# A change to a kernel

A Trainium2 kernel in Tile. Each change is traced through the code before it is run; then its result is given, and at the end why.

## The inputs

From the reference program:

~~~python
D_MODEL = 1024
BATCH = 1
SEQ = 256
DEPTH = 2
MEM_LEN = 256
HEAD_DIM = D_MODEL // 16
H_NA = 6
H_DIL = 6
H_MEM = 4
W_NA = H_NA * HEAD_DIM
W_DIL = H_DIL * HEAD_DIM
W_MEM = H_MEM * HEAD_DIM
MIX_WIDTH = W_NA + W_DIL + W_MEM
IN_WIDTH = 3 * W_NA + 3 * W_DIL + W_MEM
GRID_W = 64
NA_KH = 8
NA_KW = 16
NA_QROWS = 2
RPB_H = 2 * NA_KH - 1
RPB_W = 2 * NA_KW - 1
DIL_CFG = ((128, 1), (512, 4), (2048, 16))
DIL_QBLOCK = 128
ROPE_THETA = 10000.0
D_FF = 2816
N_EXPERTS = 8
TOP_K = 2
D_FF_EXPERT = 3584
MOE_BLOCK = 256
N_DENSE = (DEPTH + 1) // 2
N_MOE = DEPTH // 2
RMS_EPS = 1e-6
NEG_INF = -1e30
kernel_name = "hybrid_na_dilated_mem_moe_encoder"
_drawn_inputs = setup_inputs
def setup_inputs(seed: int = 0) -> dict:
    key = jax.random.key(seed)
    ks = jax.random.split(key, 24)
    f32 = jnp.float32
    def nrm(k, shape, scale):
        return jax.random.normal(k, shape, f32) * scale
    def gain(k, shape):
        return 1.0 + 0.05 * jax.random.normal(k, shape, f32)
    return {
        "x": nrm(ks[0], (BATCH, SEQ, D_MODEL), 1.0),
        "mem": nrm(ks[1], (BATCH, MEM_LEN, D_MODEL), 1.0),
        "g_attn": gain(ks[2], (DEPTH, D_MODEL)),
        "w_in": nrm(ks[3], (DEPTH, D_MODEL, IN_WIDTH), D_MODEL ** -0.5),
        "g_qk_na": gain(ks[4], (DEPTH, 2, HEAD_DIM)),
        "rpb_na": nrm(ks[5], (DEPTH, H_NA, RPB_H, RPB_W), 0.1),
        "g_qk_dil": gain(ks[6], (DEPTH, 2, HEAD_DIM)),
        "g_mem": gain(ks[7], (DEPTH, D_MODEL)),
        "w_mem_kv": nrm(ks[8], (DEPTH, D_MODEL, 2 * W_MEM), D_MODEL ** -0.5),
        "g_qk_mem": gain(ks[9], (DEPTH, 2, HEAD_DIM)),
        "g_out": gain(ks[10], (DEPTH, MIX_WIDTH)),
        "w_out": nrm(ks[11], (DEPTH, MIX_WIDTH, D_MODEL), MIX_WIDTH ** -0.5),
        "g_ffn": gain(ks[12], (DEPTH, D_MODEL)),
        "w_gate_dense": nrm(ks[13], (N_DENSE, D_MODEL, D_FF), D_MODEL ** -0.5),
        "w_up_dense": nrm(ks[14], (N_DENSE, D_MODEL, D_FF), D_MODEL ** -0.5),
        "w_down_dense": nrm(ks[15], (N_DENSE, D_FF, D_MODEL), D_FF ** -0.5),
        "w_router": nrm(ks[16], (N_MOE, D_MODEL, N_EXPERTS), D_MODEL ** -0.5),
        "w_gate_moe": nrm(ks[17], (N_MOE, N_EXPERTS, D_MODEL, D_FF_EXPERT), D_MODEL ** -0.5),
        "w_up_moe": nrm(ks[18], (N_MOE, N_EXPERTS, D_MODEL, D_FF_EXPERT), D_MODEL ** -0.5),
        "w_down_moe": nrm(ks[19], (N_MOE, N_EXPERTS, D_FF_EXPERT, D_MODEL), D_FF_EXPERT ** -0.5),
    }
def setup_inputs(seed=0):
    import zlib
    import numpy as np
    out = dict(_drawn_inputs(seed))
    spreads = {}
    factors = {}
    for name, (base, spread) in spreads.items():
        noise = np.random.default_rng([zlib.crc32(name.encode()), seed]).standard_normal(out[name].shape)
        drawn = base * np.exp(spread * noise) if base else spread * noise
        out[name] = __import__('jax').numpy.asarray(drawn.astype(out[name].dtype))
    for name, factor in factors.items():
        out[name] = (out[name] * factor).astype(out[name].dtype)
    return out
~~~

## The kernel

This version passes the check below. Parts that the changes do not touch are left out, as marked.

~~~python
import math
from contextlib import ExitStack
import concourse.bass as bass
import concourse.tile as tile
from concourse import mybir
from concourse._compat import with_exitstack
F32 = mybir.dt.float32
F32R = mybir.dt.float32r
BF16 = mybir.dt.bfloat16
I32 = mybir.dt.int32
AF = mybir.ActivationFunctionType
ALU = mybir.AluOpType
AX = mybir.AxisListType
D = 1024
T = 256
KT = D // 128
# ... lines 17 to 26 left out
DFE = 3584
# ... lines 28 to 34 left out
def encoder_kernel(ctx: ExitStack, tc: tile.TileContext, a: dict, consts: bass.AP, out: bass.AP):
    nc = tc.nc
    PSUM = bass.MemoryType.PSUM
# ... lines 38 to 48 left out
    groups = []
# ... lines 50 to 52 left out
    slots, sent = [], [None]
    raw, spl, whole, free, once = {}, {}, list(raws), [], []
    pos_ = {"dma": 0, "split": 0, "use": 0, "end": 1 << 30, "most": 1 << 30, "large": False}
    def wmat(ap, c0, n, kk=4):
        v = ap.rearrange("(k p) n -> p k n", p=128)
        return [v[:, i:i + kk, c0:c0 + n] for i in range(0, KT, kk)]
# ... lines 59 to 69 left out
    def halves(t):
        res = [t[:, :1024], t[:, 1024:]]
        joined.append((res, t))
        return res
    def give(t):
# ... lines 75 to 77 left out
        if pos_["large"]:
            for res, v in joined:
                if any(t is x for x in res) and all(any(x is y for y in free) for x in res):
                    free[:] = [y for y in free if not any(x is y for x in res)]
                    whole.append(v)
                    joined.remove((res, v))
                    break
    def fill(most=None):
        while pos_["dma"] < (most or len(groups)):
            i = pos_["dma"]
            big = i < n_dense or math.prod(groups[i].shape[1:]) > 1024
# ... lines 89 to 94 left out
            load(shaped(t, groups[i]), groups[i])
            if i < n_dense and sent:
# ... lines 97 to 99 left out
    def split_into(i, slot):
        t = raw[i]
        hi, lo = (shaped(x, groups[i]) for x in slot)
        x, xh, xl = (shaped(v, groups[i]) for v in (t, *slot))
# ... lines 104 to 107 left out
    def issue_split(engine=None):
        i = pos_["split"]
        t = raw.pop(i)
        g = groups[i]
        slot = (his[i % SPL], los[i % SPL]) if i < n_dense else slots[(i - n_dense) % len(slots)]
        hi, lo = (shaped(x, g) for x in slot)
        pieces = 2 if i < n_dense else 1
# ... lines 115 to 119 left out
        spl[i] = (hi, lo)
        pos_["split"] += 1
        if any(t is x for x in once) and pos_["dma"] + len(free) >= n_dense + ONCE:
            pass
        elif i < pos_["end"]:
            whole.append(t) if i < n_dense else give(t)
# ... lines 126 to 128 left out
    def next_group(ahead=None):
        i = pos_["use"]
        if ahead is None:
            ahead = AHEAD if i < n_dense else len(slots) - 1
        while pos_["split"] < min(len(groups), i + 1 + ahead, pos_["most"]):
            j = pos_["split"]
            if j >= n_dense and math.prod(groups[j].shape[1:]) > 1024:
                break
            issue_split()
        pos_["use"] += 1
        return spl.pop(i)
# ... lines 140 to 146 left out
    def released(i):
        whole.append(raw.pop(i)) if math.prod(groups[i].shape[1:]) > 1024 else give(raw.pop(i))
# ... lines 149 to 153 left out
    for l in range(2):
        if l == 0:
            groups += wmat(a["w_mem_kv"][0], 0, W_MEM, 4) + wmat(a["w_mem_kv"][0], W_MEM, W_MEM, 8)
        else:
            groups += wmat(a["w_mem_kv"][1], W_MEM, W_MEM, 8)
        for c0, n in proj_cols:
            groups += wmat(a["w_in"][l], c0, n, 8 if n <= 256 else 4)
        wo_v = a["w_out"][l].rearrange("(k p) n -> p k n", p=128)
        groups += [wo_v[:, 3:6, c:c + 512] for c in (0, 512)] + [wo_v[:, 6:8, :]] \
            + [wo_v[:, 0:3, c:c + 512] for c in (0, 512)]
        if l == 0:
            groups += wmat(a["w_mem_kv"][1], 0, W_MEM, 8)
            for c0 in ffn_chunks:
                groups += wmat(a["w_gate_dense"][0], c0, 256, 8) + wmat(a["w_up_dense"][0], c0, 256, 8)
            groups += wrows(a["w_down_dense"][0], 0, DFF // 128)
    n_dense = len(groups)
    def expert_groups(e, chunks, pairs=False, by_columns=False):
        wg, wu = ([v.rearrange("e (k p) n -> p (e k) n", p=128) for v in (a[nm][0, bass.ds(e, 1)],)][0]
                  for nm in ("w_gate_moe", "w_up_moe"))
        wd = a["w_down_moe"][0, bass.ds(e, 1)].rearrange("e (k p) n -> p (e k) n", p=128)
        res = []
        for i, c in enumerate(chunks):
            c0 = c * 512
            ks = range(0, KT, 2)
            order = [(w, k) for k in ks for w in (wg, wu)] if pairs else [(w, k) for w in (wg, wu) for k in ks]
            both = [w[:, k:k + 2, c0:c0 + 512] for w, k in order]
            before, this = ([wd[:, k:k + 1, :] for k in range(4 * b, 4 * b + 4)] for b in (c - 1, c))
            last = c == chunks[-1]
            if by_columns and last:
                this = [wd[:, 4 * c:4 * c + 4, k:k + 256] for k in range(0, D, 256)]
                both, before = before, both
            res += both + (before if i else []) + (this if last else [])
        return res
    def wide_groups(e, parts, by_columns=False):
        wg, wu = (a[nm][0, bass.ds(e, 1)].rearrange("e (k p) n -> p (e k) n", p=128)
                  for nm in ("w_gate_moe", "w_up_moe"))
        wd = a["w_down_moe"][0, bass.ds(e, 1)].rearrange("e (c p r) n -> p (e c) r n", p=128, r=WR)
        res = []
        for c in parts:
            res += [w[:, k:k + 1, c * WIDE:(c + 1) * WIDE] for k in range(KT) for w in (wg, wu)]
            ends = WR - 4 if by_columns and c == parts[-1] else WR
            res += [wd[:, c, r:r + 2, :] for r in range(0, ends, 2)]
            if ends < WR:
                res += [wd[:, c, ends:, k:k + 256] for k in range(0, D, 256)]
        return res
    WIDE, WR = DFE // 2, DFE // 256
    NCH = DFE // 512
    groups += expert_groups(0, list(range(NCH)))
    def mm3(ps, xs, ws, start, stop):
        (xh, xl), (wh, wl) = xs, ws
        nc.tensor.matmul(ps, xh, wh, start=start, stop=False)
        nc.tensor.matmul(ps, xh, wl, start=False, stop=False)
        return nc.tensor.matmul(ps, xl, wh, start=False, stop=stop).ins
    def rsqrt(pool, dst, src, scale, n):
        shape = [128] + (n if isinstance(n, list) else [n])
        xv, y, t = (pool.tile(shape, F32, name=f"rs_{v}{math.prod(shape)}", tag=f"rs_{v}", bufs=2) for v in "xyt")
# ... lines 210 to 216 left out
    def row_rstd(pool, dst, src):
        ss = pool.tile([128, NT, 2], F32, name="ss", bufs=2)
        for part in range(4):
            last = square(pool.tile([128, D // 2], F32, name="junk"), ss, src, part)
        rstd_of(pool, dst, ss)
        return last
# ... lines 223 to 230 left out
    def dense():
        st = ExitStack()
        with st:
            dp = st.enter_context(tc.tile_pool(name="dense", bufs=1))
            psum = st.enter_context(tc.tile_pool(name="densep", bufs=1, space=PSUM))
            cd = dp.tile([128, C_IOTA - C_MADD], F32, name="cd")
            mh1 = const.tile([128, KT, T], F32R, name="mh1", tag="m0")
            ml1 = const.tile([128, KT, T], F32R, name="ml1", tag="m1")
# ... lines 239 to 248 left out
            def bank(tag, bufs):
                return psum.tile([128, 512], F32, name=tag, tag=tag, bufs=bufs)
# ... lines 251 to 256 left out
            def transposed(src, dst_h, dst_l, gbase, l):
                for k in range(KT):
# ... lines 259 to 262 left out
                    last = nc.scalar.activation(dst_h[:, k, :], pt[:, :T], AF.Copy, scale=g)
                    nc.vector.scalar_tensor_tensor(dst_l[:, k, :], pt[:, :T], g, dst_h[:, k, :].bitcast(F32),
                                                   op0=ALU.mult, op1=ALU.subtract)
                return tc.issue_after(last.ins)
            def project(xh, xl, n, done):
                ps = [acc() for _ in range(NT)]
                kk = 0
                while kk < KT:
                    wh, wl = next_group()
                    for t in range(NT):
                        for k in range(wh.shape[1]):
                            ts = slice(t * 128, t * 128 + 128)
                            last = mm3(ps[t][:, :n], (xh[:, kk + k, ts], xl[:, kk + k, ts]),
                                       (wh[:, k, :], wl[:, k, :]), kk + k == 0, kk + k == KT - 1)
                    kk += wh.shape[1]
                for t in range(NT):
                    done(t, ps[t])
                return last
# ... lines 281 to 291 left out
            def to_heads(dst, src, c0, scale):
                pt = tr()
                for t in range(NT):
                    nc.tensor.transpose(pt[:, t * 128:(t + 1) * 128], src[:, t, c0:c0 + 128], ident)
# ... lines 296 to 299 left out
            def halves_of_heads(pool, src, c0, scale, n):
                pt = tr()
                for t in range(NT):
                    nc.tensor.transpose(pt[:, t * 128:(t + 1) * 128], src[:, t, c0:c0 + 128], ident)
                if n is None:
                    hi, lo = (pool.tile([128, T], F32R, name=f"q{i}", bufs=2) for i in "hl")
                else:
                    both = pool.tile([128, 2, T], F32R, name="kk", tag=n)
# ... lines 308 to 330 left out
            def attention_layer(l):
                with ExitStack() as sa:
                    ap = sa.enter_context(tc.tile_pool(name=f"attn{l}", bufs=1, reuse_waits="tile"))
                    wk = ap
                    u = const.tile([128, KT, 2, T], F32R, name="u", tag="u")
# ... lines 336 to 344 left out
                    if l == 0:
                        mt = ap.tile([128, NT, D], F32, name="mt", tag="bias")
                        mh = ap.tile([128, KT, T], F32R, name="mh", tag="oh")
                        ml = ap.tile([128, KT, T], F32R, name="ml", tag="ol")
# ... lines 349 to 372 left out
                    queue.dma_start(gdil, bass.AP(tensor=gd.tensor, offset=gd.offset,
# ... lines 374 to 377 left out
                    for i in range(2):
                        for par in range(2):
                            row = (l * H_NA + i * H_NA // 2) * RPB_H + NA_KH - 3 - par
                            queue.dma_start(win[i][par * 64:par * 64 + 64], bass.AP(
# ... lines 382 to 470 left out
                    def out_proj(grp, b0, banks):
                        banks, c0 = list(banks), 0
                        while c0 < D:
                            wh, wl = next_group()
# ... lines 475 to 543 left out
            def dense_ffn():
                with ExitStack() as sf:
# ... lines 546 to 556 left out
                    def turned_project(name):
                        wh, wl = next_group()
# ... lines 559 to 577 left out
                    for c0 in ffn_chunks:
# ... lines 579 to 581 left out
                        sg = turned_project("sg")
                        if c0:
                            gated(sg)
                        hc = turned_project("hc")
# ... lines 586 to 596 left out
                    for f in range(NF):
                        if f % 2 == 0:
                            wd = next_group()
                        for t in range(NT):
                            for q in range(2):
                                sl = slice(q * 512, q * 512 + 512)
# ... lines 603 to 612 left out
    def moe():
        with ExitStack() as st:
            mp = st.enter_context(tc.tile_pool(name="moe", bufs=1, reuse_waits="tile"))
            psum = st.enter_context(tc.tile_pool(name="moep", bufs=1, space=PSUM, reuse_waits="tile"))
# ... lines 617 to 625 left out
            def tr():
# ... lines 627 to 629 left out
                return psum.tile([128, 512], F32, name="tr", bufs=2)
# ... lines 631 to 677 left out
            pl = psum.tile([128, 512], F32, name="gu", bufs=2)
# ... lines 679 to 724 left out
            xs = [[v[:, 0] for v in xx], None, [v[:, 1] for v in xx]]
# ... lines 726 to 740 left out
            def gather(col, first, slot, bank, between=None):
# ... lines 742 to 747 left out
                for t in range(NT):
                    last = nc.vector.tensor_scalar(ph[:, t, :], io, at[:, t], rs[:, t:t + 1], op0=ALU.is_equal,
                                                   op1=ALU.mult)
                xh, xl = xs[slot]
                for q in range(2):
                    px = bank().rearrange("p (k c) -> p k c", k=4)
                    for k in range(4):
                        kk = q * 4 + k
# ... lines 756 to 795 left out
            for t in range(NT):
                last = nc.scalar.activation(gate[:, t, :], gate[:, t, :], AF.Exp, scale=rs[:, t:t + 1])
# ... lines 798 to 854 left out
            def small_segment(seg, w, before, after):
                col, slot, chunks, _ = seg
# ... lines 857 to 859 left out
                for q in range(2):
                    ks = slice(q * 4, q * 4 + 4)
                    nc.gpsimd.tensor_tensor(xr[:, ks, :], xs[slot][0][:, ks, :w].bitcast(F32),
                                            xs[slot][1][:, ks, :w].bitcast(F32), op=ALU.add)
                last_of_all = seg is plan[-1][0]
                rows = [cm[:, 198 + ng + j:199 + ng + j] for j in range(ng)]
                y = psum.tile([128, 2, 512], F32, name="y", bufs=1)[:, 0, :n]
                for i in range(pos_["use"], pos_["split"]):
                    spl.pop(i)
                def take_raw(many):
                    i = pos_["use"]
                    pos_["use"] += many
                    return list(range(i, i + many)), [shaped(raw[j], groups[j]) for j in range(i, i + many)]
                def gate_up(warm):
                    ps = psum.tile([128, 512], F32, name="gu", bufs=2)[:, :n]
                    for ks in ([0, 1], [2, 3], [4, 5], [6, 7]) if paired[col] else ([0, 1, 2, 3, 4, 5, 6, 7],):
                        taken, v = take_raw(len(ks))
                        half = len(ks) // 2
                        for k in ks:
                            for j in range(ng):
                                m, c0 = j * n // 512, j * n % 512
                                done = nc.tensor.matmul(ps[j * w:j * w + w, :], xr[:, k, :],
                                                 v[m * half + (k - ks[0]) // 2][:, k % 2, c0:c0 + n],
                                                 start=k == 0, stop=k == KT - 1)
                            if k % 2 and len(ks) == KT:
# ... lines 885 to 887 left out
                        if warm and ks[-1] < KT - 1:
                            busy(done.ins, 2, hg[:, 0, :T])
                    t = mp.tile([128, 512], F32, name="sg", bufs=2)[:, :n]
                    nc.scalar.copy(t, ps)
                    return t
                def turn(t):
                    nf = n // 128
                    pt = tr().rearrange("p (f c) -> p f c", f=4)[:, :nf, :]
                    for f in range(nf):
                        nc.tensor.transpose(pt[:, f, :], t[:, f * 128:(f + 1) * 128], ident)
                    s = mp.tile([128, 4, 64], F32, name="hs", tag="th", bufs=2)[:, :nf, :]
                    nc.scalar.activation(s, pt[:, :, :64], AF.Silu)
                    nc.vector.tensor_tensor(s, pt[:, :, 64:], s, op=ALU.mult)
                    return [s[:, f % nf, f // nf * w:f // nf * w + w] for f in range(4)]
                def down_columns(s):
                    for c in range(4):
                        taken, v = take_raw(1)
                        z = psum.tile([128, 512], F32, name="gu", bufs=2)[:, :256]
                        for f in range(4):
                            j = f % ng * w
                            last = nc.tensor.matmul(z[j:j + w, :], s[f], v[0][:, f, :], start=f < ng, stop=f >= 4 - ng)
                        released(taken[0])
                        finish(c, z, last.ins)
# ... lines 911 to 917 left out
                def down(s, first, last):
                    for f in range(4):
                        taken, v = take_raw(1)
                        for j in range(ng):
                            nc.tensor.matmul(y[j * w:j * w + w, :], s[f], v[0][:, 0, j * n:j * n + n],
                                             start=first and f == 0, stop=last and f == 3)
                        released(taken[0])
                s = None
                for c in chunks:
                    if last_of_all and c == chunks[-1]:
                        down(s, c == chunks[1], True)
                        take_parts()
                    t = gate_up(last_of_all and c == chunks[-1])
                    for col_, slot_, v in before[chunks.index(c):][:1]:
# ... lines 932 to 936 left out
                    if last_of_all and c == chunks[-1]:
                        combine(col, slot, cb)
                    elif s is not None:
                        down(s, c == chunks[1], False)
                    s = turn(t)
                    if c == chunks[-1]:
# ... lines 943 to 947 left out
                down(s, len(chunks) == 1, True)
                take_parts()
            def result():
                y = psum.tile([128, 2, 512], F32, name="y", bufs=1)
                return [y[:, q, :] for q in range(2)]
            def split_segment(seg, mode, before, after):
                col, slot, chunks, final = seg
# ... lines 955 to 961 left out
                if mode == "two":
                    y.append([cb() for _ in range(2)])
                def turn(hc):
                    pt = tr().rearrange("p (f c) -> p f c", f=4)
                    for f in range(4):
                        nc.tensor.transpose(pt[:, f, :], hc[:, f * 128:(f + 1) * 128], ident)
                    th = mp.tile([128, 4, 128], F32R, name="th", bufs=2)
                    tl = mp.tile([128, 4, 128], F32R, name="tl", bufs=2)
                    nc.scalar.activation(th, pt, AF.Copy)
                    nc.vector.tensor_tensor(tl, pt, th.bitcast(F32), op=ALU.subtract)
                    return th, tl
                def gate_up():
                    hcs = [mp.tile([128, 512], F32, name="sg", bufs=2) for _ in tiles]
                    ps = {}
                    def part(m, kg, i, w):
                        if i == 0 and kg == 0:
                            ps[m] = [psum.tile([128, 512], F32, name="gu", bufs=2) for _ in tiles]
                        x = xs[tiles[i]]
                        for k in range(2):
                            kk = kg * 2 + k
                            mm3(ps[m][i], (x[0][:, kk, :], x[1][:, kk, :]), (w[0][:, k, :], w[1][:, k, :]),
                                kk == 0, kk == KT - 1)
                        if kg == 3 and m == 0:
                            nc.scalar.activation(hcs[i], ps[m][i], AF.Silu)
                        elif kg == 3:
                            nc.vector.tensor_tensor(hcs[i], ps[m][i], hcs[i], op=ALU.mult)
                    if mode == "two":
                        for kg in range(4):
                            w = next_group()
                            for i in range(2):
                                part(0, kg, i, w)
                        ws = [next_group(len(slots) - 1 - kg) for kg in range(4)]
                        for i in range(2):
                            for kg in range(4):
                                part(1, kg, i, ws[kg])
                            if len(chunks) == 1:
                                hcs[i] = turn(hcs[i])
                    else:
                        for gi in range(8):
                            m, kg = (gi % 2, gi // 2) if paired[col] else (gi // 4, gi % 4)
                            part(m, kg, 0, next_group())
                    return hcs
                def down(ths, first, last):
                    for f in range(4):
                        wh, wl = next_group()
                        for i, (th, tl) in enumerate(ths):
                            for q in range(2):
                                sl = slice(q * 512, q * 512 + 512)
                                mm3(y[i][q], (th[:, f, :], tl[:, f, :]), (wh[:, 0, sl], wl[:, 0, sl]),
                                    first and f == 0, last and f == 3)
                ths = None
                for c in chunks:
                    if last_of_all and c == chunks[-1]:
                        down(ths, c == chunks[1], True)
                        take(y[0])
                    hcs = gate_up()
                    for col_, slot_, v in before[chunks.index(c):][:1]:
# ... lines 1019 to 1023 left out
                    if last_of_all and c == chunks[-1]:
                        combine(col, slot, bank)
                    elif ths is not None:
                        down(ths, c == chunks[1], False)
                    ths = hcs if mode == "two" and len(chunks) == 1 else [turn(hc) for hc in hcs]
                    if c == chunks[-1]:
                        for g in after:
                            gather(*g, bank)
                if last_of_all:
                    for c in range(4):
                        wh, wl = next_group()
                        zc = psum.tile([128, 512], F32, name="gu", bufs=2)[:, :256]
                        (th, tl), = ths
                        for f in range(4):
                            last = mm3(zc, (th[:, f, :], tl[:, f, :]), (wh[:, f, :], wl[:, f, :]), f == 0, f == 3)
                        finish(c, zc, last)
                    return
                down(ths, len(chunks) == 1, True)
                for i in reversed(range(len(tiles))):
                    v = y[i]
                    if col == 1:
                        for q in range(2):
                            if chunks[0] == 0:
                                nc.vector.tensor_copy(yacc[i][:, q, :], y[i][q])
                            else:
                                nc.vector.tensor_tensor(yacc[i][:, q, :], y[i][q], yacc[i][:, q, :], op=ALU.add)
                        v = [yacc[i][:, q, :] for q in range(2)]
                    if i and col != 1:
                        take(v, spare(slot))
                        combine(col, other, bank, spare(slot))
                    elif final and not i and col:
                        take(v)
                if final and col == 1 and mode == "one":
                    nc.vector.memset(yacc[1], 0.0)
            def woven():
                pos_["large"] = True
                for i in range(pos_["use"], pos_["split"]):
                    if i in raw:
                        released(i)
                loaded = pos_["dma"]
                few = [7, 6, 5, 3, 4]
                heavy = groups[n_dense:n_dense + 24 * NCH] + [g for c in every for g in expert_groups(ids[0], [c])]
                assert pos_["use"] == n_dense
                small = [g for e in few for g in wide_groups(ids[e - 1], [0, 1], e == few[-1])]
                order = "H" * (loaded - pos_["use"])
                n_h, n_s, due = len(order), 0, 0.0
                while n_h < len(heavy):
                    due += 0.3 if n_h < 24 * NCH else 2.1
                    order += "H"
                    n_h += 1
                    while due >= 1.0:
                        order += "S"
                        n_s += 1
                        due -= 1.0
                order += "S" * (len(small) - n_s)
                del groups[pos_["use"]:]
                streams = {"H": iter(heavy), "S": iter(small)}
                groups.extend(next(streams[v]) for v in order)
                base = pos_["use"]
                at = [base + i for i, v in enumerate(order) if v == "H"]
                n_split, n_used = [pos_["split"] - base], [0]
                ready = dict(spl)
                def split_next():
                    i = n_split[0]
                    pos_["split"] = at[i]
                    hi, lo = split_into(at[i], slots[(at[0] - n_dense + i) % len(slots)])
                    ready[at[i]] = hi, lo
                    n_split[0] += 1
                def take_heavy():
                    i = pos_["use"]
                    assert order[i - base] == "H"
                    while i not in ready:
                        split_next()
                    pos_["use"] += 1
                    return ready.pop(i)
                def take_small():
                    i = pos_["use"]
                    assert order[i - base] == "S"
                    pos_["use"] += 1
# ... lines 1103 to 1109 stand in the diff
                jobs = []
                give(mp.tile([128, 1024], F32, name="room", tag="yl"))
                fill()
                def later_combine(col, slot, of):
                    jobs.extend(lambda q=q, t=t: combine(col, slot, tr, of, [(q, t)]) for q in range(2) for t in range(NT))
                def flush():
                    while jobs:
                        jobs.pop(0)()
                def large_one(col, slot, after):
                    x, ths = xs[slot], None
                    def turn(hc):
                        pt = tr().rearrange("p (f c) -> p f c", f=4)
                        for f in range(4):
                            nc.tensor.transpose(pt[:, f, :], hc[:, f * 128:(f + 1) * 128], ident)
                        th = mp.tile([128, 4, 128], F32R, name="th", bufs=2)
                        tl = mp.tile([128, 4, 128], F32R, name="tl", bufs=2)
                        nc.scalar.activation(th, pt, AF.Copy)
                        nc.vector.tensor_tensor(tl, pt, th.bitcast(F32), op=ALU.subtract)
                        return th, tl
                    for c in [*every, NCH]:
                        if c < NCH:
                            hc = mp.tile([128, 512], F32, name="sg", bufs=2)
                            for v in range(2):
# ... lines 1133 to 1139 stand in the diff
                                    n_used[0] += 1
                                if v:
                                    nc.vector.tensor_tensor(hc, gu[v], hc, op=ALU.mult)
                                else:
                                    nc.scalar.activation(hc, gu[v], AF.Silu)
                            if c == 1:
                                jobs.append(lambda: turn_hot(one_hot(col, cm[:, :128]), phTs[slot]))
                            if c == NCH - 2:
                                jobs.extend(after)
                        if c:
                            for f in range(4):
                                yield
                                wh, wl = take_heavy()
                                for q in range(2):
                                    sl = slice(q * 512, q * 512 + 512)
                                    mm3(wide_y[q], (ths[0][:, f, :], ths[1][:, f, :]), (wh[:, 0, sl], wl[:, 0, sl]),
                                        c == 1 and f == 0, c == NCH and f == 3)
                                n_used[0] += 1
                        if c < NCH:
                            ths = turn(hc)
                    take(wide_y, spare(slot))
                    later_combine(col, slot, spare(slot))
                def large_two():
                    v2 = [g.rearrange("p (f c) -> p f c", f=2) for g in gu]
                    for c in every:
                        sg = [mp.tile([128, 2, 256], F32, name="sgw", tag="sg", bufs=2) for _ in range(2)]
                        for v in range(2):
                            for kg in range(4):
                                yield
                                if c and not v and not kg:
                                    down(1, ths, ws, c == 1)
                                w = take_heavy()
                                for k in range(2):
                                    kk = kg * 2 + k
                                    for f in range(4):
                                        o = v2[f // 2][:, f % 2, :]
                                        wh, wl = (u[:, k, f * 128:f * 128 + 128] for u in w)
                                        xh, xl = (u[:, :, kk, :] for u in xx)
                                        nc.tensor.matmul(o, wh, xh, start=kk == 0 and f % 2 == 0, stop=False)
                                        nc.tensor.matmul(o, wl, xh, start=False, stop=False)
                                        nc.tensor.matmul(o, wh, xl, start=False, stop=kk == KT - 1 and f % 2 == 1)
                                n_used[0] += 1
                            for i in range(2):
                                if v:
                                    nc.vector.tensor_tensor(sg[i], v2[i], sg[i], op=ALU.mult)
                                else:
                                    nc.scalar.activation(sg[i], v2[i], AF.Silu)
                        ths = []
                        for i in range(2):
                            th = mp.tile([128, 2, 256], F32R, name="thw", tag="th", bufs=2)
                            tl = mp.tile([128, 2, 256], F32R, name="tlw", tag="tl", bufs=2)
                            nc.scalar.activation(th, sg[i], AF.Copy)
                            nc.vector.tensor_tensor(tl, sg[i], th.bitcast(F32), op=ALU.subtract)
                            ths.append((th, tl))
                        ws = []
                        for f in range(4):
                            yield
                            ws.append(take_heavy())
                            down(0, ths, ws, c == 0, f)
                    yield
                    down(1, ths, ws, False)
# ... lines 1201 to 1203 left out
                def down(i, ths, ws, first, f=None):
                    for g in range(4) if f is None else [f]:
                        th, tl = (v[:, g % 2, i * 128:i * 128 + 128] for v in ths[g // 2])
                        wh, wl = ws[g]
                        for q in range(2):
                            sl = slice(q * 512, q * 512 + 512)
                            mm3(wide_y[q], (th, tl), (wh[:, 0, sl], wl[:, 0, sl]), g == 0, g == 3)
                        if i:
                            n_used[0] += 1
                    if f in (None, 3):
                        for q in range(2):
                            if first:
                                nc.vector.tensor_copy(yacc[i][:, q, :], wide_y[q])
                            else:
                                nc.vector.tensor_tensor(yacc[i][:, q, :], wide_y[q], yacc[i][:, q, :], op=ALU.add)
                def heavies():
                    yield from large_one(0, 0, [lambda: gather(2, 0, 2, tr)])
                    yield from large_one(2, 2, [lambda: gather(1, 0, 0, tr)])
                    flush()
                    gather(1, CAP, 2, tr)
                    yield from large_two()
                    flush()
                    fixed.extend(wide_y)
                def gather_few(col, xr):
# ... lines 1228 to 1231 left out
                    px = tr()[:, :256].rearrange("p (k c) -> p k c", k=KT)
                    for k in range(KT):
# ... lines 1234 to 1243 left out
                def few_tokens():
# ... lines 1245 to 1247 left out
                    yield
                    yb, *room = (mp.tile([128, 1024], F32, name="room", tag=v) for v in ("yh", "x10", "x11"))
                    xr = room[0][:, :256].rearrange("p (k c) -> p k c", k=KT)
# ... lines 1251 to 1253 left out
                    for e in few:
                        for c in range(2):
                            end = c and e == few[-1]
                            for k in range(KT):
                                for ps in gu_s:
                                    if k or c or ps is not gu_s[0] or e != few[0]:
                                        yield
                                    i, v = take_small()
                                    for j in range(4):
                                        done = nc.tensor.matmul(ps[sub[j], :n], xr[:, k, :], v[:, 0, j * n:j * n + n],
                                                                start=k == 0, stop=k == KT - 1)
                                    released(i)
                                if end and k < KT - 1:
                                    with tc.issue_after(done.ins):
                                        for _ in range(2):
                                            nc.tensor.matmul(gu[0][:, :T], hg[:, 0, :128], hg[:, 0, :T], start=True,
                                                             stop=True)
                            nc.scalar.activation(t, gu_s[0][:, :n], AF.Silu)
# ... lines 1272 to 1278 left out
                            last = WR - 4 if end else WR
                            for r in range(last):
                                if r % 2 == 0:
                                    yield
                                    i, v = take_small()
                                for j in range(4):
                                    nc.tensor.matmul(y[sub[j], :], s[:, r, :], v[:, r % 2, j * m:j * m + m],
                                                     start=c == 0 and r == 0, stop=c == 1 and r == last - 1)
# ... lines 1287 to 1292 left out
                    for c in range(4):
                        yield
                        i, v = take_small()
                        z = gu[c % 2][:, :256]
                        for j in range(4):
                            last = nc.tensor.matmul(z[sub[j], :], s[:, WR - 4 + j, :], v[:, j, :], start=True, stop=True)
                        released(i)
                        finish(c, z, last.ins)
# ... lines 1301 to 1303 left out
                for i, v in enumerate(order):
                    while (n_split[0] < len(at) and n_split[0] - n_used[0] < len(slots) and
# ... lines 1306 to 1310 left out
                    if v == "H" and i == at[-1] - base:
                        for _ in gens[v]:
# ... lines 1313 to 1316 left out
            while pos_["split"] < pos_["use"] + len(slots) - 1:
# ... lines 1318 to 1323 left out
            perm = mp.tile([128, NE, NE], F32, name="perm", tag="sg", bufs=2)
# ... lines 1325 to 1345 left out
            every = list(range(NCH))
            ids = nc.values_load_multi_w_load_instructions(regs[0:1, 1:8], engines=[mybir.EngineType.SP],
# ... lines 1348 to 1350 left out
            head, tail = every[:4], every[4:]
            plan = [((0, 0, every, True), [(2, 0, 2)]),
                    ((2, 2, every, True), [(7, 0, 1)]),
# ... lines 1354 to 1365 left out
                    ((3, 1, every, True), [(4, 0, 1)]),
                    ((1, 0, [6], True), []),
                    ((4, 1, every, True), [])]
            for seg, _ in plan[1:]:
                groups.extend(expert_groups(ids[seg[0] - 1], seg[2], paired[seg[0]], seg is plan[-1][0]))
            before = []
            def states():
                return [dict(raw), dict(spl), list(free), dict(pos_)]
            def restore(saved):
                for d, v in zip((raw, spl, free, pos_), saved):
                    d.clear()
                    d.extend(v) if isinstance(d, list) else d.update(v)
            def any_counts(seg, after):
                saved, left = states(), []
                def arm(mode):
                    restore(saved)
                    segment(seg, mode, before if seg[3] else [], after)
                    left.append([[(k, id(v)) for k, v in sorted(raw.items())], sorted(spl), [id(v) for v in free],
                                 dict(pos_)])
                col = seg[0]
                n = n_tok[col - 1] if col else n0
                modes = [("two", CAP), ("one", 64), (64, 32), (32, 0)][0 if col < 4 else 1:2 if col < 3 else 4]
                def choose(modes):
                    if len(modes) == 1:
                        return arm(modes[0][0])
                    with tc.If(n > modes[0][1]) as br:
                        arm(modes[0][0])
                    with br.Else():
                        choose(modes[1:])
                choose(modes)
                assert all(x == left[0] for x in left), left
            def added_next(seg):
                if seg[3]:
                    before[:] = [(*seg[:2], None)]
# ... lines 1400 to 1405 stand in the diff
            with br.Else():
                restore(then)
                for v, old in zip((groups, whole, joined), kept):
                    v[:] = old
                fixed.clear()
                first_y = result()
                any_counts(*plan[0])
                xs[1] = places_of(1)
                parts.extend(mp.tile([128, 2, 512], F32R, name=v, tag=v) for v in ("yh", "yl"))
                take(first_y)
                added_next(plan[0][0])
                for seg, after in plan[1:]:
                    any_counts(seg, after)
                    added_next(seg)
    RAW_MOE = 3
    ONCE = 72
    pos_["most"] = n_dense
    dense()
    moe()
_INS = ["x", "mem", "g_attn", "w_in", "g_qk_na", "rpb_na", "g_qk_dil", "g_mem", "w_mem_kv", "g_qk_mem",
        "g_out", "w_out", "g_ffn", "w_gate_dense", "w_up_dense", "w_down_dense", "w_router",
        "w_gate_moe", "w_up_moe", "w_down_moe"]
# ... lines 1428 to 1436 left out
    col = p % GRID_W
# ... lines 1438 to 1457 left out
def kernel(**inputs):
# ... lines 1459 to 1470 left out
    cat = [_np.asarray(inputs[nm]).reshape(16, 128) for nm in ("g_attn", "g_mem", "g_out", "g_ffn")]
    for nm in ("g_qk_na", "g_qk_mem"):
        cat.append(_np.tile(_np.asarray(inputs[nm]).reshape(4, HD), (1, 2)))
# ... lines 1474 to 1482 left out
~~~

## The check

Each version is built for the chip and then run in the instruction-level simulator with its race detector on. The run must end, and the outputs must be finite and agree with the reference within bounds. A version can fail by a data race, a semaphore race, a deadlock, NaN or inf, wrong values, a read of memory that it has not written, or a refusal by the build. The simulator fills memory that was never written with NaN and refuses most reads of bytes that still belong to an earlier tile. Tile gives a tile its slot at its first write; tiles of one tag take their slots in the order in which the code first writes them, while other ready work may be reordered; a deadlock over slots is found when the kernel is built. The race detector takes semaphore waits and drains, with what follows from them, as order. Queue order serves between TensorE's matmuls and transposes, except in the row-tile case below; on another engine it does not order a compute instruction's write after an earlier compute instruction's read, whatever the distance. It also counts as data races, when nothing orders them, two engines on one PSUM bank and 32-partition quadrant, reads included; two matmuls from different row tiles of one tiling mode into one bank and quadrant; and two Pool instructions in which different Q7 cores both read or both write the same 16 partitions, the cores being counted from each operand's start partition. A wait on an engine's compute instruction covers its earlier compute instructions. Most reads of SBUF or PSUM bytes last written under another tensor's name are refused, padding included.

## Change 1, to the kernel above

~~~diff
--- before.py
+++ after.py
@@ -1103,7 +1103,7 @@
                     return i, shaped(raw[i], groups[i])
                 bank, small_y = (psum.tile([128, 512], F32, name="tr", bufs=2) for _ in range(2))
                 gu_s = [psum.tile([128, 512], F32, name="cb", bufs=2) for _ in range(2)]
-                gu = [psum.tile([128, 512], F32, name="gu", bufs=2) for _ in range(2)]
+                gu = [early, psum.tile([128, 512], F32, name="gu", bufs=2)]
                 wide_y = result()
                 fixed.append(bank)
                 n, m = WIDE // 4, 256
@@ -1133,7 +1133,7 @@
                                 for kg in range(4):
                                     yield
                                     w = take_heavy()
-                                    for k in range(2):
+                                    for k in range(2) if col or c or v else ():
                                         kk = kg * 2 + k
                                         mm3(gu[v], (x[0][:, kk, :], x[1][:, kk, :]), (w[0][:, k, :], w[1][:, k, :]),
                                             kk == 0, kk == KT - 1)
@@ -1400,6 +1400,13 @@
                     if seg[0] == 1:
                         before.append((1, 2, [yacc[1][:, q, :] for q in range(2)]))
             sent.clear()
+            early = psum.tile([128, 512], F32, name="gu", bufs=2)
+            for kg in range(4):
+                w = spl[n_dense + kg]
+                for k in range(2):
+                    kk = kg * 2 + k
+                    mm3(early, (xs[0][0][:, kk, :], xs[0][1][:, kk, :]), (w[0][:, k, :], w[1][:, k, :]), kk == 0,
+                        kk == KT - 1)
             then, kept = states(), [list(v) for v in (groups, whole, joined)]
             with tc.If(few <= 32) as br:
                 woven()
~~~

### Trace

1. Hunks in order.
 - `gu = [early, psum.tile(...)]`: in `woven()`, the first of two "gu" banks becomes a tile made outside the branch. Tag "gu" has 2 bufs.
 - `for k in range(2) if col or c or v else ()`: drops the matmuls of `large_one` for one (col, c, v).
 - Before `then, kept = states(), ...`: makes `early` with tag "gu" and writes it with 4 x 2 `mm3` calls from `xs[0]` and `spl[n_dense + kg]`.

2. Do the moved matmuls match the dropped ones? The condition is false only for col 0, c 0, v 0. `heavies` calls `large_one` with cols 0 and 2, so one gate product of 4 groups x 2 k = 8 `mm3` calls is dropped. The new loop has kg 0..3 and k 0..1, so kk runs 0..7, with start at 0 and stop at 7. Operands are `xs[0][0]`, `xs[0][1]`, as in `large_one(0, 0, ...)`, where `x = xs[slot]`. The accumulation is the same.

3. Are the weights right? `groups += expert_groups(0, list(range(NCH)))` has `pairs=False`, so the order is wg k=0,2,4,6, then wu k=0,2,4,6. Groups `n_dense`..`n_dense+3` are therefore the gate for c=0. In `woven`, `order` begins with H, `heavy` begins with `groups[n_dense:n_dense + 24 * NCH]`, and `ready = dict(spl)`. The four `take_heavy()` calls whose matmuls are skipped return those same groups. Matches.

4. Are four splits present in `spl` at that point? `while pos_["split"] < pos_["use"] + len(slots) - 1:` runs first, and `assert pos_["use"] == n_dense` fixes the start. By this loop alone, four entries need `len(slots) >= 5`. The length of `slots` is left out; `large_two` holding four `ws` shows only that at least four exist. With four, and no earlier splits in the lines left out, `spl[n_dense+3]` would raise a KeyError at build. Not decided by the printed lines.

5. Does indexing rather than popping disturb later bookkeeping? `spl` keeps its entries, and `states()` afterwards saves them in `dict(spl)`. Woven still does `ready.pop(i)` and `n_used[0] += 1` for each skipped group. Else restores `then` and consumes them with `next_group`. The slots are re-split only later, and the new reads are tracked accesses, so Tile generates the wait. Closed.

6. Is `xs[0]` written before the new reads? Both branches begin with column 0 in slot 0 and no gather into it: `heavies` starts with `large_one(0, 0, [...])`, whose gather is for slot 2, and so is the one that `plan[0]` lists. Only `sent.clear()` and the line `then, kept = ...` stood between the earlier code and the branch. The gather was thus issued earlier, and Tile supplies the wait.

7. Does anything overwrite `early` before its Silu? In `woven`, `few_tokens` writes `gu[0]` only under `if end and k < KT - 1` and at `z = gu[c % 2]`, both for `few[-1]` at the end. The regular few-token products use `gu_s`, of tag "cb". The first reader is `nc.scalar.activation(hc, gu[v], AF.Silu)` for c=0, v=0. Then c=1 restarts with `kk == 0`, which the PSUM page of the Trainium skill says overwrites. Other matmuls cannot clear its bits from another bank.

8. Bank conflicts and legality: the operands have 128 partitions and a 512-column output, one bank, with SBUF inputs and PSUM output. The new `mm3` calls use the full array, hence no second row tile. A reader of an older "gu" tile in the same bank precedes through the slot wait. Closed.

9. Can slots deadlock? In woven, `early` plus one tile make two live "gu" tiles, as before. In Else, `early` is never read, but mode "two" makes `ps[m]` with two "gu" tiles and interleaves them over kg, so it needs both slots. `early`'s last trace access lies inside `woven`, before all Else tiles. A release that depends on all accessors can come once woven's are scheduled, and Else then sees two free slots. If the release had to wait until after the whole conditional, the first `two` arm would starve and the build would report a deadlock. No printed line shows this placement; it stays a risk.

10. In Else, is a written but unread bank harmful? The new tile starts with `start=True` at kk 0, so old bits and data do not matter. `gate_up` computes its own product in full. Values are unaffected on either branch.

11. Weighing: dataflow, weights, order and values all agree. The remaining faults are possible, not shown: first the slot held across the conditional (deadlock at build), then too few split slots (build error). The riskiest new access is woven's Silu of `early`, closed by the matching groups in step 3 and the absence of earlier writes in step 7. The forecast is a pass, with deadlock as the main alternative.

Verdict before the run: it passes the check (chance of passing: 64 in 100).

### Result

The version deadlocked.

~~~text
DeadlockException: Deadlock detected!
Tile gu_10684 (needed by I-10646, BassTileConditionalBlock from kernel.py::1391) is waiting for a slot of tag 'gu' (without tag= or offset=, a tile's tag is its name) of pool 'moep' (bufs=2); only 1 of that tag's slots is held (by gu_5105), but this control-flow block can't start until as many are free as its body uses.
If the tiles on a line above must be live at the same time, raise bufs= for their tag or give some of them another tag.
  line 1486, in kernel: with _tile.TileContext(nc) as tc:
~~~

## Trying a fix

Step 9's risk: `gu_5105`, evidently `early`, holds one of tag `gu`'s 2 slots; `gu_10684` belongs to the body of line 1391's `tc.If(n > modes[0][1])`, which needs both. Holding both tiles before the branch and alternating them there removes the slot request; retagging would need spare PSUM.

~~~diff
--- before.py
+++ after.py
@@ -872,5 +872,5 @@
                     return list(range(i, i + many)), [shaped(raw[j], groups[j]) for j in range(i, i + many)]
                 def gate_up(warm):
-                    ps = psum.tile([128, 512], F32, name="gu", bufs=2)[:, :n]
+                    ps = next_gu()[:, :n]
                     for ks in ([0, 1], [2, 3], [4, 5], [6, 7]) if paired[col] else ([0, 1, 2, 3, 4, 5, 6, 7],):
                         taken, v = take_raw(len(ks))
@@ -903,5 +903,5 @@
                     for c in range(4):
                         taken, v = take_raw(1)
-                        z = psum.tile([128, 512], F32, name="gu", bufs=2)[:, :256]
+                        z = next_gu()[:, :256]
                         for f in range(4):
                             j = f % ng * w
@@ -976,5 +976,5 @@
                     def part(m, kg, i, w):
                         if i == 0 and kg == 0:
-                            ps[m] = [psum.tile([128, 512], F32, name="gu", bufs=2) for _ in tiles]
+                            ps[m] = [next_gu() for _ in tiles]
                         x = xs[tiles[i]]
                         for k in range(2):
@@ -1033,5 +1033,5 @@
                     for c in range(4):
                         wh, wl = next_group()
-                        zc = psum.tile([128, 512], F32, name="gu", bufs=2)[:, :256]
+                        zc = next_gu()[:, :256]
                         (th, tl), = ths
                         for f in range(4):
@@ -1104,5 +1104,5 @@
                 bank, small_y = (psum.tile([128, 512], F32, name="tr", bufs=2) for _ in range(2))
                 gu_s = [psum.tile([128, 512], F32, name="cb", bufs=2) for _ in range(2)]
-                gu = [early, psum.tile([128, 512], F32, name="gu", bufs=2)]
+                gu = list(gus)
                 wide_y = result()
                 fixed.append(bank)
@@ -1401,5 +1401,10 @@
                         before.append((1, 2, [yacc[1][:, q, :] for q in range(2)]))
             sent.clear()
-            early = psum.tile([128, 512], F32, name="gu", bufs=2)
+            gus = [psum.tile([128, 512], F32, name="gu", bufs=2) for _ in range(2)]
+            early = gus[0]
+            nc.vector.memset(gus[1], 0.0)
+            def next_gu():
+                gus.append(gus.pop(0))
+                return gus[-1]
             for kg in range(4):
                 w = spl[n_dense + kg]
~~~

No printed line inside either branch now asks for a `gu` slot. The two tiles alternate, so paired products stay in different banks, and each reuse starts with `start=True` after tracked readers. The memset gives the second tile its slot before the branch. The new risk is a left-out line that still makes a `gu` tile there, for instance in `busy` or `finish`; it would starve. A pass is the likelier outcome. Chance of passing: 77 in 100.

The patched version passed the check.

The pass confirms that, with both banks held before the branch and no printed slot request inside it, the build completes; it was not run on a chip. It does not show which arm ran, nor that the memset was needed, as no hunk was tested alone. The patch cures the fault and keeps the early product. In the Else arm it gives up the slot-by-slot assignment of those banks: the two tiles now simply alternate there. `woven()` keeps one fixed pair, as it did before the change.

## Why change 1 failed

The deciding rule comes from the message, read with the patch that passed: a control-flow block cannot start until as many slots of a tag are free as its body uses beyond those that its own tiles already hold. A tile written before a conditional and read inside one arm still holds its slot while the other arm's nested block waits. Before the change both of `woven()`'s tiles were made inside `woven()`, so neither held a slot for the Else arm.

On a chip. The build stops while the instructions are being ordered, so no program exists and nothing reaches a chip.

The trace in hindsight. Step 9 went wrong. It had the right pieces: `early` live over the branch, and mode "two" wanting both slots. It then took the favourable case: "A release that depends on all accessors can come once woven's are scheduled, and Else then sees two free slots." Nothing checked supported a release between the arms.

The sum of one held slot and two wanted, against `bufs=2`, was available before the run and should have led the forecast instead of standing as "a risk".

Step 4's KeyError did not come about: the failing version got as far as the ordering of instructions, and the patched version, which keeps the four `spl` reads, passed. Steps 2 and 3 on the moved matmuls agree with the printed code; the pass is in keeping with them, though it does not show which arm the check's inputs took.

To carry over. When a tile that a control-flow block does not use stays live across that block, add the slot it holds to the slots of the same tag that the block's body uses, and compare the sum with `bufs`. A tile written before a conditional and used in only one arm counts in this way against the blocks nested in the other arm. Do not count on a release between the arms.
